# A change to a kernel

A Trainium2 kernel in raw Bass. Each change is traced through the code before it is run; then its result is given, and at the end why.

## The inputs

From the reference program:

~~~python
D_MODEL = 1024
BATCH = 1
SEQ = 256
DEPTH = 1
CTX_LEN = 256
GRID_W = 64
A_HEADS = 4
A_DK = 128
A_DV = 128
A_KW = A_HEADS * A_DK
A_VW = A_HEADS * A_DV
A_CHUNK = 64
B_GROUPS = 4
B_GW = 128
B_W = B_GROUPS * B_GW
B_CHUNK = 2 * GRID_W
D_FF = -(-8 * D_MODEL // (3 * 256)) * 256
N_MOD = 6
EPS = 1e-6
CTX_STATE_COLS = 2 * A_KW + A_VW
SPLIT_IDX = (A_KW, 2 * A_KW, 2 * A_KW + A_VW, 3 * A_KW + A_VW, 3 * A_KW + 2 * A_VW,
             3 * A_KW + 2 * A_VW + B_W, 3 * A_KW + 2 * A_VW + 2 * B_W,
             3 * A_KW + 2 * A_VW + 2 * B_W + D_MODEL)
IN_COLS = 3 * A_KW + 2 * A_VW + 2 * B_W + 2 * D_MODEL
DEPTH_2 = 2
GLA_HEADS = 4
GLA_DK = 128
GLA_DV = 256
GLA_GATE_RANK = 16
GLA_GATE_TAU = 16.0
GLA_CHUNK = 64
GLA_PROJ = GLA_HEADS * (2 * GLA_DK + 2 * GLA_DV) + GLA_GATE_RANK
SWA_HEADS = 16
SWA_KV_HEADS = 4
SWA_GROUP = SWA_HEADS // SWA_KV_HEADS
SWA_HEAD_DIM = 64
SWA_WINDOW = 128
SWA_BLOCK = 128
ROT_DIM = SWA_HEAD_DIM // 4
ROPE_THETA = 500000.0
def setup_inputs(seed=0):
    out = dict(first_inputs(seed))
    for name, value in second_inputs(seed + 1).items():
        if name != "x":
            out[name + "_2"] = value
    return out
def setup_inputs(seed=0):
    import zlib
    import numpy as np
    out = dict(_drawn_inputs(seed))
    spreads = {}
    factors = {'ctx': 6.684,
     'c_ctx': 8.0,
     'b_mod': 3.808,
     'g_norm_a': 3.344,
     'ln_v_g': 5.54,
     'ln_v_b': 8.0,
     'b_s': 3.652,
     'norm_g_2': 3.778,
     'gla_b_g2_2': 4.394,
     'gla_norm_g_2': 7.933,
     'kv_mod_b_2': 6.692,
     'kv_norm_g_2': 8.0,
     'swa_sinks_2': 64.0,
     'final_norm_g_2': 8.841}
    for name, (base, spread) in spreads.items():
        noise = np.random.default_rng([zlib.crc32(name.encode()), seed]).standard_normal(out[name].shape)
        drawn = base * np.exp(spread * noise) if base else spread * noise
        out[name] = __import__('jax').numpy.asarray(drawn.astype(out[name].dtype))
    for name, factor in factors.items():
        out[name] = (out[name] * factor).astype(out[name].dtype)
    return out
~~~

## The kernel

This version passes the check below. Parts that the changes do not touch are left out, as marked.

~~~python
from contextlib import ExitStack
import numpy as np
from concourse import bass, mybir
D, T, P, KT = 1024, 256, 128, 8
FF = 2816
FT = FF // P
HEADS, CHUNK, NCH = 4, 64, 4
RING = 4
SLOT = 2048
EXPERTS, PH, TOPK = 16384, 8, 16
EPS = 1e-6
PAIRS = EXPERTS // (2 * P)
# ... lines 13 to 28 left out
class Counts:
    def __init__(self, sems):
        self.sems = sems
# ... lines 32 to 34 left out
        return n if self.i is None or name not in self.rates else n + self.i * self.rates[name]
    def skip(self, name, n):
        self.seen[name] = self.seen.get(name, 0) + n
# ... lines 38 to 68 left out
def build(nc, a, out):
    f32, u32, i32 = mybir.dt.float32, mybir.dt.uint32, mybir.dt.int32
    ALU, ACT, AX = mybir.AluOpType, mybir.ActivationFunctionType, mybir.AxisListType
    MUL, ADD, SUB = ALU.mult, ALU.add, ALU.subtract
    ctx = ExitStack()
    with ctx:
# ... lines 75 to 79 left out
        H = sb("H", [P, KT, 2 * T])
        ring_at = nc.sbuf_base
        ring = sb("ring", [P, RING, SLOT])
        xT = sb("xT", [P, KT, T])
        f32r = mybir.dt.float32r
        h_split = nc.alloc_sbuf_tensor_at("h_split", [P, 2, KT, T], f32r, offset=h_at)
# ... lines 86 to 93 left out
        modc = sb("modc", [P, 64])
        kvm = sb("kvm", [P, 16])
        cact = sb("cact", [P, 24])
        gain = sb("gain", [P, 2, 8])
# ... lines 98 to 100 left out
        macc = sb("macc", [P, 3, T])
        arena_at = nc.sbuf_base
# ... lines 103 to 107 left out
        def slot(n):
            return ring[:, n % RING, :]
# ... lines 110 to 116 left out
        def kt(ap, k=KT):
            return ap.rearrange("p (k t) -> p k t", k=k)
        hT = H[:, :, :].rearrange("p k t -> p (k t)")[:, 0:KT * T].rearrange("p (k t) -> p k t", k=KT)
        hT2 = H[:, :, :].rearrange("p k t -> p (k t)")[:, KT * T:2 * KT * T].rearrange("p (k t) -> p k t", k=KT)
        Hc, Hx = H[:, :, 0:T], H[:, :, T:2 * T]
        ident, ones, iota = C("ident"), C("ones"), C("iota")
        BK = [ctx.enter_context(nc.psum_tensor(f"bank{i}", [P, 512], f32)) for i in range(8)]
        NAMES = (["consts_in", "x_in", "ctx_in", "mix_in", "sub_in", "wgl_in", "pos_in", "wg2_in", "cact", "act_step", "dve_step",
                  "mod_acc", "mod_v", "mod_turn", "mod_bank", "proj", "turn", "bank4", "bank5", "sq", "ms", "var", "std", "h",
                  "q_hi", "q_lo", "hi", "split", "lb", "gate", "gates_f", "logf", "expo", "exps", "lin_in",
                  "scores", "masked", "dstate", "state", "o_sum", "o_bank0", "o_bank1", "osq", "oms", "ovar", "ostd",
                  "o_done", "wctx", "s0", "s0_in", "vln", "sgu", "merged", "rows", "y_out", "out_done", "trig",
# ... lines 129 to 135 stand in the diff
        M1 = cut([("fg0", 2048), ("fg1", 2048), ("cum0", 2048), ("cum1", 2048),
                  ("qi0", 1024), ("qi1", 1024), ("ki0", 1024), ("ki1", 1024), ("qd0", 1024), ("qd1", 1024),
                  ("kd0", 1024), ("kd1", 1024), ("tA", 1024), ("tB", 1024), ("q", 1024), ("og", 1024), ("u", 1024),
                  ("vN", 2048), ("vS", 1024), ("sc", 1024), ("kN", 512), ("St", 1536), ("S0", 1024),
                  ("oT", 1024), ("dec", 32), ("stat", 32)] + MIX_SIZES)
        mix_in = arena[:, 31808 - 2048:31808 - 2048 + 2560]
# ... lines 142 to 147 stand in the diff
        wd_split = nc.alloc_sbuf_tensor_at("wd_split", [P, 2, 2, SLOT], f32r, offset=arena_at + 4 * (after_m2 + 2 * FT * T))
        M3 = cut([("cum0", 1024), ("qi0", 1024), ("ki0", 1024), ("kd0", 1024), ("tA", 1024), ("q", 1024), ("k", 1024),
# ... lines 150 to 155 stand in the diff
                    ("cand2", 512), ("cv", 128), ("ci", 128), ("ca", 128), ("cb", 128), ("caf", 128), ("cbf", 128),
                    ("sel", 768), ("eq", 2048), ("hP", 2048)]
        M5_AT = 32768 - sum(n for _, n in M5_SIZES)
        M5 = cut([("gated", M5_AT)] + M5_SIZES)
        G = arena[:, :].rearrange("p (i t) -> p i t", i=P)
# ... lines 161 to 168 left out
        hP = M5["hP"].rearrange("p (k t) -> p k t", k=KT)
# ... lines 170 to 187 left out
        SECTIONS = ([(a["w_mod"], 1, "mod_v" if n in OWN else "mod_acc", 1) for n in range(8)]
# ... lines 189 to 199 left out
                    + [(a["gla_qk"], 1, "proj", 2), (a["kv_mod"], 1, "mod_acc", 1)] * 4
                    + [(a["gla_v"], 1, "proj", 2), (a["kv_mod"], 1, "mod_acc", 1)] * 4
                    + [(a["gla_og"], 4, "proj", 2), (a["gla_out"], 4, "proj", 2)]
                    + peer_sections(0)
# ... lines 204 to 216 stand in the diff
                QUERY.append(range(n, n + panels))
            n += panels if signal is not None else 0
        LOADS_BEFORE, PROJ_BEFORE, loads, n = [], [], [0, 0], 0
        projs = 0
        for _, panels, signal, per in SECTIONS:
# ... lines 222 to 252 left out
        def _(sync):
# ... lines 254 to 257 left out
            sync.dma_start(xT[:, :, :], a["xT"]).then_inc(sems["x_in"], 16)
# ... lines 259 to 326 left out
        def _(pe):
            e = Counts(sems)
            mm = pe.matmul
            panel = [0]
            def next_panel():
                n = panel[0]
                pe.wait_ge(sems[f"loaded{n % RING}"], e.more(f"loaded{n % RING}", 16))
                panel[0] += 1
                return slot(n)
            def ring_bank():
                b = 4 + e.tile % 2
                if e.refill(f"bank{b}"):
                    pe.wait_ge(sems[f"bank{b}"], e.freed(f"bank{b}"))
                e.tile += 1
                return BK[b]
# ... lines 342 to 348 left out
                    pe.wait_ge(sems["mod_row"], len(done))
# ... lines 350 to 371 left out
                        pe.wait_ge(sems["mod_row"], q - 2)
# ... lines 373 to 375 left out
                own_turned(1).then_inc(sems["mod_cols"], 1)
# ... lines 377 to 382 left out
            def mod_between(n):
                while between["turned"] < between["summed"]:
                    m = between["turned"]
                    pe.wait_ge(sems["mod_acc"], e.more("mod_acc"))
                    for j in range(2):
                        c = (between["first"] + m) * 2 + j
                        last = mm(BK[6][:, c:c + 1], macc[:, m % 2, j * P:(j + 1) * P], ones[:, 0:1], start=True, stop=True)
                    last.then_inc(sems["mod_turn"], 1)
                    between["turned"] += 1
                between["summed"] += n
                for _ in range(n):
                    e.skip(f"loaded{panel[0] % RING}", 16)
                    panel[0] += 1
# ... lines 396 to 403 left out
            def fresh(k, blocks=1, name="h"):
                pe.wait_ge(sems[name], e.more(name, blocks))
            def proj_cols(panels, rhs, width, ks=KT, tiles=2, cols=P, first=False, name="h"):
                for n in range(panels):
                    w = next_panel().rearrange("p (k c) -> p k c", k=ks)
                    for j in range(tiles):
                        bank = ring_bank()
                        for k in range(ks):
                            if first and n == 0 and j == 0:
                                fresh(k, int(first), name)
                            last = mm(bank[:, 0:width], w[:, k, j * P:(j + 1) * P], rhs(k), start=(k == 0), stop=(k == ks - 1))
                        last.then_inc(sems["proj"], 1)
            def proj_rows(panels, lhs, tts):
                for _ in range(panels):
                    w = next_panel().rearrange("p (k c) -> p k c", k=KT)
                    for tt in range(tts):
                        bank = ring_bank()
                        for k in range(KT):
                            last = mm(bank[:, 0:2 * P], lhs(k, tt), w[:, k, :], start=(k == 0), stop=(k == KT - 1))
                        last.then_inc(sems["proj"], 1)
# ... lines 424 to 535 left out
                    last.then_inc(sems["proj"], 1)
# ... lines 537 to 557 left out
                            last.then_inc(sems["proj"], 1)
# ... lines 559 to 647 left out
            def x_tiles(n):
                for _ in range(n):
# ... lines 650 to 654 left out
                    for k in range(KT):
                        half = slice(m % 2 * P, m % 2 * P + P)
# ... lines 657 to 660 left out
                    last.then_inc(sems["proj"], 1)
# ... lines 662 to 675 left out
                    last.then_inc(sems["s0"], 1)
# ... lines 677 to 715 left out
            pe.wait_ge(sems["o_done"], e.more("o_done"))
            oT = kt(M1["oT"], 4)
# ... lines 718 to 732 left out
            def up(p):
                w = wd_split[:, p % 2, :, :].rearrange("p s (k c) -> p s k c", k=KT)
                banks = []
                def part(j, a_, b_, first, last_one):
# ... lines 737 to 744 left out
                        last.then_inc(sems["proj"], 1)
                pe.wait_ge(sems["up_hi"], 2 * p + 2)
                if p == 0:
                    pe.wait_ge(sems["up_lo"], 1)
# ... lines 749 to 758 left out
                            pe.wait_ge(sems["up_lo"], p + 1)
# ... lines 760 to 766 left out
            def down(n, j, d, a_, b_):
# ... lines 768 to 773 left out
                pe.wait_ge(sems["hf_lo"], n + 1)
                for j in range(2):
                    pe.wait_ge(sems["wd_hi"], 2 * n + j + 1)
                    for a_, b_ in ((0, 0), (0, 1), (1, 0)):
                        if a_ == 1:
                            pe.wait_ge(sems["wd_lo"], 2 * n + j + 1)
# ... lines 780 to 785 left out
            pe.wait_ge(sems["hf_lo"], FT // 2)
            pe.wait_ge(sems["wd_hi"], FT)
            pe.wait_ge(sems["wd_lo"], FT)
            for d in range(KT):
# ... lines 790 to 792 left out
                if d % 2:
                    last.then_inc(sems["down"] if d < 7 else sems["rows"], 1)
            for k in range(KT):
# ... lines 796 to 798 left out
                    pe.wait_ge(sems["var"], e.freed("var"))
                mm(BK[7][:, 0:T], ones, hT[:, k, :], start=(k == 0), stop=(k == KT - 1), skip_group_check=True)
# ... lines 801 to 810 stand in the diff
            for h in range(HEADS):
# ... lines 812 to 834 stand in the diff
            pe.wait_ge(sems["lin_in"], e.more("lin_in"))
# ... lines 836 to 848 left out
                lin_out(M3, h, 1, 2, v3, None)
# ... lines 850 to 857 stand in the diff
            kq_panel = [None]
            def kq_tile(m, h):
                if m % 2 == 0:
                    kq_panel[0] = next_panel().rearrange("p (k c) -> p k c", k=KT)
# ... lines 862 to 866 left out
                last.then_inc(sems["proj"], 1)
            def rot(n, back):
                pe.wait_ge(*e.tile_out(back))
                src = kS[:, n, :] if n < 4 else qS[:, n - 4, :]
# ... lines 871 to 881 left out
                last.then_inc(sems["proj"], 1)
# ... lines 883 to 894 left out
                    pe.wait_ge(sems["att_sfree"], e.more("att_sfree"))
# ... lines 896 to 942 left out
        def _(act):
            e = Counts(sems)
            A = act.activation
            def evac(name, dst, func, width=T, split=None, **kw):
# ... lines 947 to 949 left out
                src = BK[b][:, 0:width]
# ... lines 951 to 962 stand in the diff
            def norm(src, dst, shift, name=None):
                squares(src, dst, name)
                std_root()
                if shift is not None:
                    for k in range(KT):
                        act.wait_ge(sems["hs"], e.more("hs"))
                        A(dst[:, k, :], dst[:, k, :], ACT.Identity, bias=modc[:, shift + k:shift + k + 1]).then_inc(sems["h"], 1)
# ... lines 970 to 978 left out
            def lin_copy(m, h, E):
                oT, osq = kt(m["oT"], 4 * E), kt(m["osq"] if E == 2 else m["tA"], 4 * E)
                act.wait_ge(sems["o_sum"], e.more("o_sum"))
                src = BK[2 + h % 2][:, 0:E * T].rearrange("p (x t) -> p x t", x=E)
                A(oT[:, h * E:(h + 1) * E, :], src, ACT.Copy)
                A(osq[:, h * E:(h + 1) * E, :], src, ACT.Square).then_inc(sems[f"o_bank{h % 2}"], 1)
            def lin_root(root_buf):
                act.wait_ge(sems["ovar"], e.more("ovar"))
                A(root_buf, root_buf, ACT.Sqrt).then_inc(sems["ostd"], 1)
            def peer(l, scale_col, shift):
                def hi_q(h):
                    m = QUERY[l][h]
                    act.wait_ge(sems[f"loaded{m % RING}"], 16 * (m // RING + 1 + (PAIRS * l if m % RING < 2 else 0)))
# ... lines 992 to 1002 stand in the diff
                    A(h_split[:, 0, k, :], hP[:, k, :], ACT.Identity, bias=modc[:, shift + k:shift + k + 1]).then_inc(sems["h"], 1)
# ... lines 1004 to 1006 left out
                def hi(b):
                    r, j = b // 2 % 2, b % 2
                    if j == 0:
                        act.wait_ge(sems[f"loaded{r}"], e.more(f"loaded{r}", 16))
                    return r, j
                def hi_u(b):
                    r, j = hi(b)
                    A(t_split[:, 1 - j, 0, :].rearrange("p (k c) -> p k c", k=KT),
                      ring[:, r, :].rearrange("p (k j c) -> p j k c", k=KT, j=2)[:, j], ACT.Copy).then_inc(sems["hi"], 1)
# ... lines 1016 to 1060 left out
                        act.wait_ge(sems["proj"], done + b - 1)
# ... lines 1062 to 1116 left out
                    act.wait_ge(sems["hs"], e.more("hs"))
# ... lines 1118 to 1125 left out
                act.wait_ge(sems["cums"], e.more("cums"))
# ... lines 1127 to 1129 left out
                last.then_inc(sems["wexp"], 1)
# ... lines 1131 to 1194 left out
            act.wait_ge(sems["vvar"], e.more("vvar"))
# ... lines 1196 to 1199 left out
            e.tiles("proj", 16)
            def hi_up(p):
                m = UP[p]
                act.wait_ge(sems[f"loaded{m % RING}"], 16 * (m // RING + 1))
                for j in range(2):
                    half = slice(j * D, (j + 1) * D)
                    A(wd_split[:, p % 2, 0, half], slot(m)[:, half], ACT.Copy).then_inc(sems["up_hi"], 1)
# ... lines 1207 to 1212 left out
                act.wait_ge(sems["hs"], e.more("hs"))
# ... lines 1214 to 1216 left out
            def hf_hi(n):
                A(hf_split[:, 0, 2 * n:2 * n + 2, :], hf[:, 2 * n:2 * n + 2, :], ACT.Copy).then_inc(sems["hf_hi"], 1)
            def hi_down(n):
                m = DOWN[n]
                act.wait_ge(sems[f"loaded{m % RING}"], 16 * (m // RING + 1))
                for j in range(2):
                    half = slice(j * D, (j + 1) * D)
                    A(wd_split[:, n % 2, 0, half], slot(m)[:, half], ACT.Copy).then_inc(sems["wd_hi"], 1)
# ... lines 1225 to 1234 left out
                e.tiles("proj", 2)
                act.wait_ge(sems["proj"], e.seen["proj"])
# ... lines 1237 to 1243 left out
            hf_hi(FT // 2 - 1)
            for n in range(2, FT // 2):
# ... lines 1246 to 1251 stand in the diff
                A(hT2[:, k, :], xT[:, k, :], ACT.Square, scale=V("g_final")[:, k:k + 1]).then_inc(sems["sq"], 1)
# ... lines 1253 to 1261 stand in the diff
            A(M3["glT"][0:16, :], BK[evac_gl][0:16, 0:T], ACT.Copy).then_inc(sems[f"bank{evac_gl}"], 1)
            zA, zB = kt(M3["zA"], 4), kt(M3["zB"], 4)
# ... lines 1264 to 1267 left out
            A(M3["zB"], M3["zA"], ACT.Abs).then_inc(sems["act_step"], 1)
            act.wait_ge(sems["act_step"], e.stepped())
            A(M3["zB"], M3["zB"], ACT.Exp, scale=-1.0).then_inc(sems["act_step"], 1)
            act.wait_ge(sems["act_step"], e.stepped())
# ... lines 1272 to 1277 stand in the diff
            A(M3["ki0"], M3["cum0"], ACT.Exp, scale=-tau)
            A(M3["kd0"], M3["tA"], ACT.Exp, scale=tau)
            A(M3["dec"][:, 0:16].rearrange("p (h c) -> p h c", h=4), chunks(M3["cum0"])[:, :, :, CHUNK - 1], ACT.Exp,
# ... lines 1281 to 1294 stand in the diff
            for h in range(HEADS):
                if h + 1 < HEADS:
                    lin_turned(M3, h + 1, 1)
                    if h < 2:
                        og_tiles(1)
                lin_copy(M3, h, 2)
# ... lines 1301 to 1306 stand in the diff
            def shifts(dst, cols):
                for k in range(KT):
                    act.wait_ge(sems["hs"], e.more("hs"))
                    A(dst[:, k, :], dst[:, k, :], ACT.Identity, bias=cols[:, k:k + 1]).then_inc(sems["h"], 1)
            shifts(hT, kvm)
            for g in range(4):
                evac("proj", kt(M4["kS"], 4)[:, g, :], ACT.Copy)
                if g == 0:
                    act.wait_ge(sems["trig"], e.more("trig"))
                    A(M4["sinT"], M4["ang"][:, 0:T], ACT.Sin)
                    A(M4["cosT"], M4["ang"][:, T:2 * T], ACT.Sin, scale=-1.0, bias=C("half_pi")).then_inc(sems["rope_in"], 1)
# ... lines 1318 to 1364 left out
        def _(dve):
            e = Counts(sems)
            TT, TS, STT = dve.tensor_tensor, dve.tensor_scalar, dve.scalar_tensor_tensor
# ... lines 1368 to 1372 left out
            panel = [0]
# ... lines 1374 to 1379 left out
                    dve.tensor_copy(mod_rows[0:2, n * 2 * P:(n + 1) * 2 * P], BK[q % 4][0:2, 0:2 * P]).then_inc(sems["mod_row"], 1)
# ... lines 1381 to 1407 left out
                dve.wait_ge(sems["mod_cols"], 1)
# ... lines 1409 to 1413 left out
            def mod_between(n, c_col):
                for _ in range(n):
                    r, m = panel[0] % RING, mods[0]
                    panel[0] += 1
                    dve.wait_ge(sems[f"loaded{r}"], e.more(f"loaded{r}", 16))
                    w = ring[:, r, :].rearrange("p (k c) -> p k c", k=KT)
                    if m > 1:
                        dve.wait_ge(sems["mod_turn"], m - 1)
                    mods[0] += 1
                    acc = macc[:, m % 2, :]
                    TS(acc, w[:, 0, :], cact[:, c_col:c_col + 1], None, MUL).then_inc(sems["dve_step"], 1)
                    dve.wait_ge(sems["dve_step"], e.stepped())
                    for k in range(1, KT):
                        ins = STT(acc, w[:, k, :], cact[:, c_col + k:c_col + k + 1], acc, MUL, ADD)
                        if k < KT - 1:
                            ins.then_inc(sems["dve_step"], 1)
                            dve.wait_ge(sems["dve_step"], e.stepped())
                    ins.then_inc(sems["mod_acc"], 1)
# ... lines 1432 to 1445 left out
            def norm(src, dst, g, shift):
# ... lines 1447 to 1451 left out
                for k in range(KT):
                    ins = STT(dst[:, k, :], src[:, k, :], g[:, k:k + 1], nrm[:, 0, :], MUL, MUL)
                    if shift:
                        ins.then_inc(sems["hs"], 1)
                if not shift:
                    ins.then_inc(sems["h"], KT)
            def residual(name, gate, mods_behind=(), also={}):
                for k in range(KT):
                    bank, free = ring_tile(name)
                    STT(xT[:, k, :], bank[:, 0:T], modc[:, gate + k:gate + k + 1], xT[:, k, :], MUL, ADD).then_inc(free, 1)
                    if k in mods_behind:
                        used(1)
                        mod_between(1, 16)
                    if k in also:
# ... lines 1466 to 1472 stand in the diff
                    dve.wait_ge(sems["scores"], e.more("scores"))
                    if h >= 2:
                        dve.wait_ge(sems["o_sum"], lins[0] + h - 1)
                    for d in range(dirs):
                        for hf in range(2):
                            rows, cols = slice(64 * hf, 64 * hf + 64), slice(64 * hf, 64 * hf + 64)
                            src = BK[h % 2][:, :].rearrange("p (q n) -> p q n", q=4)
                            ins = dve.copy_predicated(sc[rows, h % 2, 2 * d:2 * d + 2, cols],
                                                      masks[rows, d, :, :], src[rows, 2 * d:2 * d + 2, cols])
                    ins.then_inc(sems["masked"], 1)
                    for d in range(dirs):
                        dve.wait_ge(sems["dstate"], e.more("dstate"))
                        for r in range(3):
                            c = r if d == 0 else NCH - 1 - r
                            dec = m["dec"][:, d * 16 + h * 4 + c:d * 16 + h * 4 + c + 1]
                            b, col = BK[6 + c % 2], c // 2 * E * P
                            before = s0(d, h) if r == 0 else state(m, h, d, r - 1, dirs, E)
                            if before is None:
                                ins = dve.tensor_copy(state(m, h, d, r, dirs, E), b[:, col:col + E * P])
                            else:
                                ins = STT(state(m, h, d, r, dirs, E), before, dec, b[:, col:col + E * P], MUL, ADD)
                            if r < 2:
# ... lines 1495 to 1500 stand in the diff
                dve.wait_ge(sems["oms"], e.more("oms"))
                for pair in range(2):
                    ins = TS(root_buf[:, pair * 512:(pair + 1) * 512], BK[pair][:, :], 1.0 / dv, EPS, MUL, ADD)
                ins.then_inc(sems["ovar"], 1)
                dve.wait_ge(sems["ostd"], e.more("ostd"))
                dve.reciprocal(root_buf, root_buf).then_inc(sems["dve_step"], 1)
                dve.wait_ge(sems["dve_step"], e.stepped())
            def normed(root_buf, dv):
                oT = kt(M1["oT"], 4)
                roots(root_buf, dv)
                for h in range(HEADS):
                    ins = STT(oT[:, h, :], oT[:, h, :], V("g_norm_a")[:, 0:1], root_buf[:, h * T:(h + 1) * T], MUL, MUL)
# ... lines 1513 to 1518 stand in the diff
                    dve.wait_ge(*og_out[b])
                    STT(oT[:, b, :], oT[:, b, :], V("gla_norm_g")[:, b % 2:b % 2 + 1], og[:, b, :], MUL, MUL).then_inc(sems["dve_step"], 1)
# ... lines 1521 to 1525 left out
                roots(root_buf, dv)
                for b in range(8):
# ... lines 1528 to 1533 stand in the diff
                norm(xT, hP, gain[:, 0, :], True)
                for k in range(KT):
                    dve.wait_ge(sems["h"], H_PEER[l] * KT + k + 1)
                    STT(h_split[:, 1, k, :], hP[:, k, :], modc[:, 24 + k:25 + k], h_split[:, 0, k, :].bitcast(f32), ADD, SUB
                        ).then_inc(sems["h_lo"], 1)
# ... lines 1539 to 1574 left out
                def rank(tt, name, k):
# ... lines 1576 to 1604 left out
                    elif name == "where":
                        half, part = k // 3, k % 3
# ... lines 1607 to 1635 left out
                def gate(g, blocks):
                    dve.wait_ge(sems["g_store"], GROUPS * l + g + 1)
                    part = G[:, 0:blocks, 4 * g:4 * g + 4]
                    TT(part, part, BK[6 + g % 2][:, :].rearrange("p (t i) -> p i t", t=4)[:, 0:blocks, :], MUL
                       ).then_inc(sems["g_gate"], 1)
                def mix(b):
# ... lines 1642 to 1645 left out
                    part = arena[:, b * T:b * T + n]
# ... lines 1647 to 1659 left out
                e.tiles("proj", 16)
# ... lines 1661 to 1666 left out
                        e.tiles("proj", 1)
# ... lines 1668 to 1745 left out
                STT(Hc[:, k, :], ctxT[:, k, :], gain[:, 1, k:k + 1], macc[:, 0, :], MUL, MUL).then_inc(sems["hs"], 1)
                ins = STT(Hx[:, k, :], xT[:, k, :], gain[:, 0, k:k + 1], nrm[:, 0, :], MUL, MUL)
                ins.then_inc(sems["hs"], 1)
            dve.wait_ge(sems["hs"], 2 * KT)
# ... lines 1750 to 1762 left out
                ins.then_inc(sems["cums"], 1)
                TS(fg[d], fg[d], -1.0, 1.0, MUL, ADD).then_inc(sems["dve_step"], 1)
                dve.wait_ge(sems["cums"], d + 1)
# ... lines 1766 to 1777 left out
            e.tiles("proj", 4)
# ... lines 1779 to 1786 left out
            e.tiles("proj", 4)
# ... lines 1788 to 1794 left out
                dve.wait_ge(sems["wexp"], e.more("wexp"))
# ... lines 1796 to 1809 left out
                dve.wait_ge(sems["s0"], e.more("s0"))
                dve.tensor_copy(S0[:, d, :, :], BK[3 + 4 * (1 - d)][:, :].rearrange("p (h n) -> p h n", h=4)).then_inc(sems["s0_in"], 1)
            e.tiles("proj", 8)
            for _ in range(4):
                e.tiles("turn", 1)
                e.tiles("proj", 1)
# ... lines 1816 to 1831 left out
                e.tiles("proj", 1)
            e.tiles("proj", 4 + 4)
            e.tiles("turn", 6)
            v_out = e.tile_out()
            e.tiles("proj", 4 + 8)
# ... lines 1837 to 1846 left out
            TS(stat[:, 12:14], stat[:, 7:10:2], EPS, None, ADD).then_inc(sems["vvar"], 1)
            dve.wait_ge(sems["vstd"], e.more("vstd"))
# ... lines 1849 to 1869 left out
            e.tiles("proj", 4)
# ... lines 1871 to 1876 left out
                bank, free = ring_tile("proj")
# ... lines 1878 to 1882 left out
                bank, free = ring_tile("proj")
# ... lines 1884 to 1891 left out
            def lo_up(p):
                for j in range(2):
                    half = slice(j * D, (j + 1) * D)
                    dve.wait_ge(sems["up_hi"], 2 * p + j + 1)
                    ins = TT(wd_split[:, p % 2, 1, half], slot(UP[p])[:, half], wd_split[:, p % 2, 0, half].bitcast(f32), SUB)
                ins.then_inc(sems["up_lo"], 1)
# ... lines 1898 to 1904 left out
                    ).then_inc(sems["h_lo"], 1)
            hf = kt(M2["hf"], FT)
            sil = M2["sil"].rearrange("p (b j t) -> p b j t", b=2, j=2)
            def hf_lo(n):
                dve.wait_ge(sems["hf_hi"], n + 1)
                part = slice(2 * n, 2 * n + 2)
                TT(hf_split[:, 1, part, :], hf[:, part, :], hf_split[:, 0, part, :].bitcast(f32), SUB).then_inc(sems["hf_lo"], 1)
            def lo_down(n):
                for j in range(2):
                    half = slice(j * D, (j + 1) * D)
                    dve.wait_ge(sems["wd_hi"], 2 * n + j + 1)
                    TT(wd_split[:, n % 2, 1, half], slot(DOWN[n])[:, half], wd_split[:, n % 2, 0, half].bitcast(f32), SUB
                       ).then_inc(sems["wd_lo"], 1)
            for n in range(FT // 2):
                e.tiles("proj", 2)
# ... lines 1920 to 1927 left out
                    bank, free = ring_tile("proj")
# ... lines 1929 to 1943 left out
            for k in range(KT):
                if k % 2 == 0:
                    dve.wait_ge(*((sems["down"], k // 2 + 1) if k < 6 else (sems["rows"], FT // 2)))
                STT(xT[:, k, :], BK[k // 2][:, k % 2 * T:(k % 2 + 1) * T], modc[:, 40 + k:41 + k], xT[:, k, :], MUL, ADD
                    ).then_inc(sems["x_new"], 1)
            dve.wait_ge(sems["x_new"], KT)
            mod_out(0, 48, V("mod_b_2")[:, 0:48])
            STT(gain[:, 0, :], modc[:, 8:16], 1.0, V("norm_g_2")[:, 0:8], ADD, MUL).then_inc(sems["modulated"], 1)
            dve.wait_ge(sems["modulated"], 1)
            TT(gain[:, 0, :], gain[:, 0, :], V("g_final"), MUL).then_inc(sems["dve_step"], 1)
            dve.wait_ge(sems["dve_step"], e.stepped())
            dve.wait_ge(sems["ms"], e.more("ms"))
            TS(nrm[:, 0, :], BK[7][:, 0:T], 1.0 / D, EPS, MUL, ADD).then_inc(sems["dve_step"], 1)
            dve.wait_ge(sems["dve_step"], e.stepped())
            STT(nrm[:, 1, :], nrm[:, 0, :], float(EPS * D), BK[7][:, T:2 * T], MUL, ADD).then_inc(sems["var"], 1)
            dve.wait_ge(sems["std"], e.more("std"))
# ... lines 1960 to 1966 stand in the diff
            for k in range(KT):
                ins = STT(xT[:, k, :], xT[:, k, :], V("g_final")[:, k:k + 1], nrm[:, 0, :], MUL, MUL)
# ... lines 1969 to 1971 left out
            dve.wait_ge(sems["zln"], e.more("zln"))
            STT(M3["cum0"], M3["zA"], 0.0, M3["zB"], ALU.min, SUB).then_inc(sems["dve_step"], 1)
# ... lines 1974 to 1979 left out
            x4 = chunks(M3["cum0"])
            TT(chunks(M3["tA"]), x4[:, :, :, CHUNK - 1:CHUNK].broadcast_to([P, 4, NCH, CHUNK]), x4, SUB).then_inc(sems["expo"], 1)
# ... lines 1982 to 1987 stand in the diff
            dve.wait_ge(*e.tile_out())
            dve.wait_ge(sems["exps"], e.more("exps"))
            TT(M3["qi0"], M3["qi0"], M3["q"], MUL)
# ... lines 1991 to 1998 stand in the diff
            og_out = []
            for turns, tiles in ((1, 1), (1, 1), (1, 1), (1, 1), (0, 4)):
                e.tiles("turn", turns)
# ... lines 2002 to 2009 stand in the diff
            STT(gain[:, 1, :], modc[:, 8:16], 1.0, V("norm_g_2")[:, 16:24], ADD, MUL)
            STT(gain[:, 0, :], kvm[:, 8:16], 1.0, V("kv_norm_g"), ADD, MUL).then_inc(sems["modulated"], 1)
            dve.wait_ge(sems["modulated"], 2)
# ... lines 2013 to 2035 left out
                STT(hT2[:, k, :], xT[:, k, :], gain[:, 1, k:k + 1], nrm[:, 0, :], MUL, MUL).then_inc(sems["hs"], 1)
            kS, qS, tR = kt(M4["kS"], 4), kt(M4["qS"], 8), M4["tR"].rearrange("p (b t) -> p b t", b=2)
            def rope(n):
                dst = kS[:, n, :] if n < 4 else qS[:, n - 4, :]
# ... lines 2040 to 2047 left out
            e.tiles("proj", 1)
            for n in range(3):
                e.tiles("proj", 1)
                rope(n)
            e.tiles("proj", 1)
            rope(3)
            e.tiles("proj", 1)
# ... lines 2055 to 2068 left out
                dve.wait_ge(sems["att_sfree"], h + 1)
# ... lines 2070 to 2086 left out
                    e.tiles("proj", 1)
# ... lines 2088 to 2101 left out
        def _(pool):
            e = Counts(sems)
            pool.dma_start(subT, a["subT"][0]).then_inc(sems["sub_in"], 16)
            pool.wait_ge(sems["modulated"], 1)
            pool.dma_start(wgl, a["gla_gl"]).then_inc(sems["wgl_in"], 16)
            pool.dma_start(M3["wg2"][0:16, :], a["gla_wg2"]).then_inc(sems["wg2_in"], 16)
            def lo_q(l, h):
                for j in range(2):
                    half = slice(j * D, (j + 1) * D)
# ... lines 2111 to 2118 left out
            pool.wait_ge(sems["modulated"], 2)
# ... lines 2120 to 2204 left out
~~~

## The check

Each version is built for the chip and then run in the instruction-level simulator with its race detector on. The run must end, and the outputs must be finite and agree with the reference within bounds. A version can fail by a data race, a semaphore race, a deadlock, NaN or inf, wrong values, a read of memory that it has not written, or a refusal by the build. The simulator fills memory that was never written with NaN and refuses most reads of bytes that still belong to an earlier tile.

## Change 1, to the kernel above

~~~diff
--- before.py
+++ after.py
@@ -129,7 +129,7 @@
                   "roped", "rope_in", "att_s", "att_max", "att_exp", "att_p", "att_o", "att_bank0", "att_bank1",
                   "peer_sm", "peer_ex", "routes", "ranked", "rank_bank0", "rank_bank1", "rank_bank2", "rank_bank3",
                   "p2", "p2_act", "square", "g_mm", "g_gate", "g_store", "negated", "mixed", "w_hi", "w_ready", "w_free0", "vpad",
-                  "mod_row", "mod_cols", "att_sfree", "hs", "vvar", "vstd", "modulated", "wexp", "cums", "zln", "up_hi", "up_lo", "h_lo", "hf_hi", "hf_lo", "wd_hi", "wd_lo", "down", "x_new", "xstd", "mod_in0", "mod_in1"]
+                  "mod_row", "mod_cols", "att_sfree", "hs", "vvar", "vstd", "modulated", "wexp", "cums", "zln", "up_hi", "up_lo", "h_lo", "hf_hi", "hf_lo", "wd_hi", "wd_lo", "down", "x_new", "xstd", "gla_hi", "gla_lo", "wgl_hi", "wgl_lo", "o_hi", "o_lo", "mod_in0", "mod_in1"]
                  + [f"loaded{i}" for i in range(RING)])
         sems = {n: ctx.enter_context(nc.semaphore(n)) for n in NAMES}
         block = ctx.enter_context(nc.Block())
@@ -142,6 +142,7 @@
         W_ = {0: M1["St"][:, 0:1024], 1: M1["oT"]}
         mod_rows = M1["fg0"]
         own_sums = M1["fg1"][:, 0:1024].rearrange("p (n s c) -> p n s c", n=2, s=2)
+        ring_lo = nc.alloc_sbuf_tensor_at("ring_lo", [P, RING, SLOT], f32r, offset=ring_at)
         M2 = cut([("hf", FT * T), ("sil", 1024)])
         after_m2 = FT * T + 1024
         hf_split = nc.alloc_sbuf_tensor_at("hf_split", [P, 2, FT, T], f32r, offset=arena_at + 4 * after_m2)
@@ -150,6 +151,10 @@
                   ("og", 2048), ("vN", 2048), ("sc", 1024), ("kN", 512), ("St", 1536), ("oT", 2048), ("dec", 32),
                   ("glT", 256), ("zA", 1024), ("zB", 1024), ("wg2", 512), ("osq", 2048), ("wgl", 128)])
         wgl = M3["wgl"].rearrange("p (k r) -> p k r", k=8)
+        g_hi = nc.alloc_sbuf_tensor_at("g_hi", [P, 2, SLOT], f32r, offset=arena_at + 4 * 26112)
+        wgl_split = nc.alloc_sbuf_tensor_at("wgl_split", [P, 2, KT, 16], f32r, offset=arena_at + 4 * 30208)
+        o_hi = nc.alloc_sbuf_tensor_at("o_hi", [P, KT, T], f32r, offset=arena_at + 4 * 9216)
+        o_lo = nc.alloc_sbuf_tensor_at("o_lo", [P, KT, T], f32r, offset=arena_at + 4 * 14336)
         M4 = cut([("kS", 1024), ("vS", 512), ("vP", 2048), ("cosT", 256), ("sinT", 256), ("qS", 2048), ("tR", 512),
                   ("sS", 768), ("pS", 768), ("pT", 768), ("oS", 2048), ("am", 64), ("ang", 1024), ("pos", 256), ("band", 384)])
         M5_SIZES = [("sm", 64), ("qT", 4096), ("s2", 256), ("topv", 512), ("topi", 512), ("topif", 256), ("cand", 512),
@@ -204,13 +209,17 @@
                     + [(a["kv_k"], 2, "proj", 2), (a["kv_v"], 1, "proj", 2),
                        (a["swa_q"], 4, "proj", 2), (a["swa_out"], 4, "proj", 2)]
                     + peer_sections(1))
-        UP, DOWN, n = [], [], 0
+        GLA_DRAM = [a[name] for name in ("gla_qk", "gla_v", "gla_og", "gla_out")]
+        GLA, UP, DOWN, n = [], [], [], 0
         for dram, panels, signal, _ in SECTIONS:
+            if dram in GLA_DRAM:
+                GLA += range(n, n + panels)
             if dram is a["w_up"]:
                 UP += range(n, n + panels)
             if dram is a["w_down"]:
                 DOWN += range(n, n + panels)
             n += panels if signal is not None else 0
+        GL_H = 3
         QUERY, n = [], 0
         for _, panels, signal, _ in SECTIONS:
             if signal == "q_lo":
@@ -801,10 +810,16 @@
                 last = mm(BK[7][:, T:2 * T], ones, hT2[:, k, :], start=False, stop=(k == KT - 1), skip_group_check=True)
             last.then_inc(sems["ms"], 1)
             pe.wait_ge(sems["wgl_in"], e.more("wgl_in", 16))
+            pe.wait_ge(sems["wgl_hi"], 1)
             bank = ring_bank()
-            for k in range(KT):
-                fresh(k)
-                last = mm(bank[0:16, 0:T], wgl[:, k, :], hT[:, k, :], start=(k == 0), stop=(k == KT - 1))
+            for a_, b_ in ((0, 0), (1, 0), (0, 1)):
+                if a_ == 1:
+                    pe.wait_ge(sems["wgl_lo"], 1)
+                for k in range(KT):
+                    if a_ == 0:
+                        fresh(k, 1, "h_lo" if b_ else "h")
+                    last = mm(bank[0:16, 0:T], wgl_split[:, a_, k, :], h_split[:, b_, k, :],
+                              start=(a_ == b_ == k == 0), stop=(b_ == 1 and k == KT - 1))
             last.then_inc(sems["turn"], 1)
             pe.wait_ge(sems["wg2_in"], e.more("wg2_in", 16))
             pe.wait_ge(*e.tile_out())
@@ -812,23 +827,38 @@
                 bank = ring_bank()
                 mm(bank[:, 0:T], M3["wg2"][0:16, h * P:(h + 1) * P], M3["glT"][0:16, :], start=True, stop=True).then_inc(sems["turn"], 1)
             mod_start(0)
-            for _ in range(4):
-                proj_cols(1, lambda k: hT[:, k, :], T)
+            def gla_tile(p, j):
+                if j == 0:
+                    pe.wait_ge(sems["gla_hi"], 2 * p + 2)
+                    e.skip(f"loaded{panel[0] % RING}", 16)
+                    panel[0] += 1
+                wh = g_hi[:, p % 2, :].rearrange("p (k c) -> p k c", k=KT)
+                wl = ring_lo[:, GLA[p] % RING, :].rearrange("p (k c) -> p k c", k=KT)
+                part = slice(j * P, (j + 1) * P)
+                bank = ring_bank()
+                for w, b_ in ((wh, 0), (wh, 1), (wl, 0)):
+                    if w is wl and j == 0:
+                        pe.wait_ge(sems["gla_lo"], p + 1)
+                    for k in range(KT):
+                        if p == 12 and j == 0 and w is wh:
+                            fresh(k, 1, "o_lo" if b_ else "o_hi")
+                        if p < 4 or 8 <= p < 12:
+                            lhs, rhs = w[:, k, part], h_split[:, b_, k, :]
+                        elif p < 8:
+                            lhs, rhs = h_split[:, b_, k, part], w[:, k, :]
+                        else:
+                            lhs, rhs = w[:, k, part], (o_lo if b_ else o_hi)[:, k, :]
+                        last = mm(bank[:, 0:T], lhs, rhs, start=(w is wh and b_ == k == 0), stop=(w is wl and k == KT - 1))
+                last.then_inc(sems["proj"], 1)
+            for p in range(8):
+                for j in range(2):
+                    gla_tile(p, j)
                 mod_between(1)
-            for _ in range(4):
-                proj_rows(1, lambda k, tt: hT[:, k, tt * P:(tt + 1) * P], 2)
-                mod_between(1)
-            og_panel = [None, 0]
+            og_now = [0]
             def og_tiles(n):
                 for _ in range(n):
-                    j = og_panel[1] % 2
-                    if j == 0:
-                        og_panel[0] = next_panel().rearrange("p (k c) -> p k c", k=KT)
-                    bank = ring_bank()
-                    for k in range(KT):
-                        last = mm(bank[:, 0:T], og_panel[0][:, k, j * P:(j + 1) * P], hT[:, k, :], start=(k == 0), stop=(k == KT - 1))
-                    last.then_inc(sems["proj"], 1)
-                    og_panel[1] += 1
+                    gla_tile(8 + og_now[0] // 2, og_now[0] % 2)
+                    og_now[0] += 1
             vN3 = M3["vN"].rearrange("p (t n) -> p t n", t=2)
             def v3(tt, h):
                 return vN3[:, tt, h * 2 * P:(h + 1) * 2 * P]
@@ -850,8 +880,9 @@
             og_tiles(1)
             lin_squares(M3, 2)
             og_tiles(4)
-            o8 = kt(M3["oT"], 8)
-            proj_cols(4, lambda k: o8[:, k, :], T, first=True, name="o_done")
+            for p in range(12, 16):
+                for j in range(2):
+                    gla_tile(p, j)
             peer(0)
             norm(hT)
             kS, qS = kt(M4["kS"], 4), kt(M4["qS"], 8)
@@ -951,12 +982,20 @@
                 if split:
                     src = src.rearrange("p (t n) -> p t n", t=split)
                 A(dst, src, func, **kw).then_inc(sems[f"bank{b}"], 1)
-            def squares(src, dst, name):
+            def squares(src, dst, name, behind={}):
                 for k in range(KT):
                     if name:
                         e.tiles(name, 1)
                         act.wait_ge(*e.tile_out())
                     A(dst[:, k, :], src[:, k, :], ACT.Square).then_inc(sems["sq"], 1)
+                    if k in behind:
+                        behind[k]()
+            def hi_g(p):
+                m = GLA[p]
+                act.wait_ge(sems[f"loaded{m % RING}"], 16 * (m // RING + 1))
+                for j in range(2):
+                    half = slice(j * D, (j + 1) * D)
+                    A(g_hi[:, p % 2, half], slot(m)[:, half], ACT.Copy).then_inc(sems["gla_hi"], 1)
             def std_root():
                 act.wait_ge(sems["var"], e.more("var"))
                 A(nrm[:, 1, :], nrm[:, 0, :], ACT.Sqrt).then_inc(sems["std"], 1)
@@ -992,11 +1031,19 @@
                     for j in range(2):
                         half = slice(j * D, (j + 1) * D)
                         A(q_split[:, h % 2, 0, half], slot(m)[:, half], ACT.Copy).then_inc(sems["q_hi"], 1)
+                def split_14():
+                    hi_g(14)
+                    hi_q(0)
+                def split_15():
+                    hi_g(15)
+                    hi_q(1)
                 if l == 0:
                     act.wait_ge(sems["o_done"], 1 + 8)
-                hi_q(0)
-                hi_q(1)
-                squares(xT, hP, "proj")
+                    squares(xT, hP, "proj", {1: split_14, 3: split_15})
+                else:
+                    hi_q(0)
+                    hi_q(1)
+                    squares(xT, hP, "proj")
                 std_root()
                 for k in range(KT):
                     act.wait_ge(sems["hs"], e.more("hs"))
@@ -1246,6 +1293,7 @@
                 act.wait_ge(sems["rows"], n - 1)
                 hi_down(n)
             e.skip("rows", FT // 2)
+            hi_g(0)
             for k in range(KT):
                 act.wait_ge(sems["x_new"], k + 1)
                 A(hT[:, k, :], xT[:, k, :], ACT.Square)
@@ -1253,9 +1301,12 @@
             act.wait_ge(sems["var"], e.more("var"))
             A(nrm[:, 1, :], nrm[:, 1, :], ACT.Sqrt, scale=1.0 / D).then_inc(sems["std"], 1)
             A(nrm[:, 0, :], nrm[:, 0, :], ACT.Sqrt).then_inc(sems["xstd"], 1)
+            act.wait_ge(sems["wgl_in"], 16)
+            A(wgl_split[:, 0, :, :], wgl, ACT.Copy).then_inc(sems["wgl_hi"], 1)
             for k in range(KT):
                 act.wait_ge(sems["hs"], e.more("hs"))
-                A(hT[:, k, :], hT[:, k, :], ACT.Identity, bias=modc[:, k:k + 1]).then_inc(sems["h"], 1)
+                A(h_split[:, 0, k, :], hT2[:, k, :], ACT.Identity, bias=modc[:, k:k + 1]).then_inc(sems["h"], 1)
+            hi_g(1)
             evac_gl = 4 + e.tile % 2
             e.tile += 1
             act.wait_ge(sems["turn"], e.more("turn"))
@@ -1272,6 +1323,8 @@
             A(M3["zB"], M3["zB"], ACT.Ln, bias=ones[:, 0:1]).then_inc(sems["zln"], 1)
             for h in range(4):
                 evac("proj", kt(M3["q"], 4)[:, h, :], ACT.Copy, scale=float(P) ** -0.5)
+                if h % 2:
+                    hi_g(2 + h // 2)
             act.wait_ge(sems["expo"], e.more("expo"))
             tau = 1.0 / 16.0
             A(M3["qi0"], M3["cum0"], ACT.Exp, scale=tau)
@@ -1281,14 +1334,19 @@
               scale=tau).then_inc(sems["exps"], 1)
             for h in range(4):
                 evac("proj", kt(M3["k"], 4)[:, h, :], ACT.Copy)
+                if h % 2:
+                    hi_g(4 + h // 2)
             vN3 = M3["vN"].rearrange("p (t n) -> p t n", t=2)
             for c in range(4):
                 for tt in range(2):
                     evac("proj", vN3[:, tt, c * 2 * P:(c + 1) * 2 * P], ACT.Copy)
+                hi_g(6 + c)
             og_now = [0]
             def og_tiles(n):
                 for _ in range(n):
                     evac("proj", kt(M3["og"], 8)[:, og_now[0], :], ACT.Silu)
+                    if og_now[0] % 2 and og_now[0] < 7:
+                        hi_g(10 + og_now[0] // 2)
                     og_now[0] += 1
             lin_turned(M3, 0, 1)
             og_tiles(1)
@@ -1301,6 +1359,10 @@
             og_tiles(1)
             lin_root(M3["zA"])
             og_tiles(4)
+            for b in range(KT):
+                act.wait_ge(sems["o_done"], 1 + b + 1)
+                A(o_hi[:, b, :], kt(M3["oT"], 8)[:, b, :], ACT.Copy).then_inc(sems["o_hi"], 1)
+            hi_g(13)
             peer(0, 32, 24)
             squares(xT, hT, "turn")
             std_root()
@@ -1466,7 +1528,7 @@
                         also[k]()
                 dve.wait_ge(*e.tile_out())
             lins = [0, 0]
-            def lin(m, dirs, E, root_buf, dv, s0, last_steps):
+            def lin(m, dirs, E, root_buf, dv, s0, last_steps, behind=None):
                 sc = m["sc"].rearrange("p (b q n) -> p b q n", b=2, q=4)
                 oT = kt(m["oT"], 4 * E)
                 for h in range(HEADS):
@@ -1495,6 +1557,8 @@
                                 ins.then_inc(sems["dve_step"], 1)
                                 dve.wait_ge(sems["dve_step"], e.stepped())
                         ins.then_inc(sems["state"], 1)
+                    if behind is not None:
+                        behind(h)
                 lins[0] += HEADS
                 last_steps(root_buf, dv)
             def roots(root_buf, dv):
@@ -1513,6 +1577,15 @@
                 ins.then_inc(sems["dve_step"], 1)
                 dve.wait_ge(sems["dve_step"], e.stepped())
                 TT(M1["oT"], M1["oT"], M1["og"], MUL).then_inc(sems["o_done"], 1)
+            def lo_g(p):
+                for j in range(2):
+                    half = slice(j * D, (j + 1) * D)
+                    dve.wait_ge(sems["gla_hi"], 2 * p + j + 1)
+                    ins = TT(ring_lo[:, GLA[p] % RING, half], slot(GLA[p])[:, half], g_hi[:, p % 2, half].bitcast(f32), SUB)
+                ins.then_inc(sems["gla_lo"], 1)
+            def o_rest(b):
+                dve.wait_ge(sems["o_hi"], b + 1)
+                TT(o_lo[:, b, :], kt(M3["oT"], 8)[:, b, :], o_hi[:, b, :].bitcast(f32), SUB).then_inc(sems["o_lo"], 1)
             def gated(root_buf, dv):
                 oT, og = kt(M3["oT"], 8), kt(M3["og"], 8)
                 def gate_block(b):
@@ -1528,6 +1601,12 @@
                     if b >= 4:
                         dve.wait_ge(sems["dve_step"], gate_block(b))
                     TT(oT[:, b, :], oT[:, b, :], root_buf[:, b // 2 * T:(b // 2 + 1) * T], MUL).then_inc(sems["o_done"], 1)
+                    if b == 1:
+                        lo_g(12)
+                    if b:
+                        o_rest(b - 1)
+                o_rest(7)
+                lo_g(13)
             iota16 = iota[:, 0:16].unsqueeze(1).broadcast_to([P, P, 16])
             def peer(l):
                 make_gain(0, 32, V("norm_g_2")[:, (2 * l + 1) * 8:(2 * l + 2) * 8])
@@ -1960,7 +2039,14 @@
             dve.reciprocal(macc[:, 2, :], nrm[:, 1, :]).then_inc(sems["dve_step"], 1)
             dve.wait_ge(sems["dve_step"], e.stepped())
             for k in range(KT):
-                STT(hT[:, k, :], xT[:, k, :], gain[:, 0, k:k + 1], macc[:, 2, :], MUL, MUL).then_inc(sems["hs"], 1)
+                STT(hT2[:, k, :], xT[:, k, :], gain[:, 0, k:k + 1], macc[:, 2, :], MUL, MUL).then_inc(sems["hs"], 1)
+            dve.wait_ge(sems["wgl_hi"], 1)
+            TT(wgl_split[:, 1, :, :], wgl, wgl_split[:, 0, :, :].bitcast(f32), SUB).then_inc(sems["wgl_lo"], 1)
+            for k in range(KT):
+                dve.wait_ge(sems["h"], GL_H * KT + k + 1)
+                STT(h_split[:, 1, k, :], hT2[:, k, :], modc[:, k:k + 1], h_split[:, 0, k, :].bitcast(f32), ADD, SUB
+                    ).then_inc(sems["h_lo"], 1)
+            lo_g(0)
             dve.wait_ge(sems["xstd"], 1)
             dve.reciprocal(nrm[:, 0, :], nrm[:, 0, :]).then_inc(sems["dve_step"], 1)
             dve.wait_ge(sems["dve_step"], e.stepped())
@@ -1982,6 +2068,7 @@
             dve.memset(M3["sc"], 0.0).then_inc(sems["dve_step"], 1)
             dve.wait_ge(sems["dve_step"], e.stepped())
             for n in range(4):
+                lo_g(n + 1)
                 used(1)
                 mod_between(1, 16)
             e.tiles("proj", 8)
@@ -1991,8 +2078,10 @@
             TT(M3["ki0"], M3["ki0"], M3["k"], MUL)
             TT(M3["kd0"], M3["kd0"], M3["k"], MUL).then_inc(sems["lin_in"], 1)
             for n in range(4):
+                lo_g(n + 5)
                 used(1)
                 mod_between(1, 16)
+            lo_g(9)
             mod_out(0, 16, V("kv_mod_b"), dst=kvm)
             used(4)
             e.tiles("proj", 8)
@@ -2002,8 +2091,13 @@
                 for _ in range(tiles):
                     e.tiles("proj", 1)
                     og_out.append(e.tile_out())
-            lin(M3, 1, 2, M3["zA"], 2 * P, lambda d, h: None, gated)
-            residual("proj", 16)
+            def behind_gated(h):
+                if h == 0:
+                    lo_g(10)
+                if h == 3:
+                    lo_g(11)
+            lin(M3, 1, 2, M3["zA"], 2 * P, lambda d, h: None, gated, behind_gated)
+            residual("proj", 16, also={1: lambda: lo_g(14), 3: lambda: lo_g(15)})
             used(4)
             peer(0)
             mod_out(0, 48, V("mod_b_2")[:, 48:96])
~~~

### Trace

1. Hunks in order.
- Six semaphores are added: gla_hi, gla_lo, wgl_hi, wgl_lo, o_hi, o_lo.
- `ring_lo` is an f32r alias over `ring`.
- `g_hi`, `wgl_split`, `o_hi`, `o_lo` are placed at arena words 26112, 30208, 9216, 14336.
- `GLA` collects 16 panel indices; `GL_H = 3`.
- PE: the gate matmul becomes three passes; `gla_tile` replaces the panel loops, `og_tiles` and the output projection.
- ACT: `hi_g(0..15)`, the `wgl_hi` copy, `h_split[:, 0]` built from `hT2`, the o_hi copies, and `hi_q(0)`/`hi_q(1)` moved inside `squares`.
- DVE: `lo_g(0..15)`, `o_rest`, the wgl and h remainders, and hooks in `lin` and `residual`.

2. Space. M3 sums to cum0 0, qi0 1024, ki0 2048, kd0 3072, tA 4096, q 5120, k 6144, og 7168, vN 9216, sc 11264, kN 12288, St 12800, oT 14336, dec 16384, glT 16416, zA 16672, zB 17696, wg2 18720, osq 19232, wgl 21280 to 21408. So `o_hi` is vN exactly and `o_lo` is oT exactly. M2 ends at 6656, hf_split at 17920, wd_split at 26112. `g_hi` begins there and ends at 30208; `wgl_split` ends at 30464. M5 sums to 12352, so it starts at 20416, with cand at 26112, eq at 28672 and hP at 30720. Hence hP clears wgl_split, and g_hi overlaps only cand through eq.

3. Does `h_split` clash with its source? Both cover H: half 0 is hT, half 1 is hT2. DVE writes hT2[k] and increments hs; ACT reads hT2[k], writes h_split[0][k] and increments h. DVE then waits `GL_H * KT + k + 1` and overwrites hT2[k] in place. The old squares in hT and hT2 were read by PE before `ms`, on which DVE waited. For GL_H, `fresh(k, int(first), name)` allows two blocks per k, and the context and x norms write Hc and Hx, which suggests 16; the MLP adds 8. That makes 24, but the increments of the first two norms are left out.

4. Gate matmul. Passes run (0,0), (1,0), (0,1). `start=(a_==b_==k==0)` holds once; stop holds once at b_=1, k=7. h is waited on in pass one, wgl_lo at pass two, h_lo in pass three. ACT waits wgl_in 16 before copying; DVE waits wgl_hi before subtracting. DVE's hs loop precedes that wait, so neither queue closes a cycle. The output is 16 partitions by 256 fp32, within one bank. Whether the PE's h_lo count from the MLP goes through `e.more` is left out.

5. First trips of the panel loop. Let base = GLA[0]; GLA[1] = base+2, GLA[2] = base+4, with mod panels between. hi_g(0) and hi_g(1) run early, lo_g(0) before the xstd wait. Panel 0 waits gla_hi 2, then gla_lo 1. After q tiles 0 and 1 are evacuated ACT does hi_g(2) into slot 0. Could PE or DVE still read that slot? PE's proj for both tiles precedes the evacuation, and PE waited `gla_lo` p+1, so lo_g(0) is finished too.

6. Ring reload. lo_g(p) overwrites the ring slot. Reload is gated on proj counts, still two per panel, and PE waits gla_lo before reading `wl`, so a reload follows both the ACT read and the DVE write. The PE skips 16 on loaded for each panel, the same count as next_panel took.

7. Middle trip for a cycle. DVE's n=3 trip does lo_g(4), needing hi_g(4), after k tile 1, thus panel 2 finished. Panel 2 needs lo_g(2), done at n=1. ACT's `expo` wait is met before DVE's loop. Panel base+8 follows mod 3, whose slot needs mod 1, also finished at n=1. PE's `mod_between` after p=2 wants mod_acc 2, met. In the second loop lo_g(5) needs panel 3, lo_g(6) panel 4, lo_g(7) panel 5, lo_g(8) panel 6; each remainder was made at least two trips earlier. lo_g(9) needs panel 7 and the slot of mod 6 (base+13), done. No cycle follows.

8. Gate tiles. ACT's og order is 0 before the loop, 1 and 2 at h=0,1, 3 after it, then lin_root, then 4..7. hi_g(10) follows og 1, hi_g(11) og 3, hi_g(12) og 5. DVE's lo_g(10) after head 0 needs only og 1, panel 8, prepared before lin. lo_g(11) after head 3 needs og 3, which on ACT comes behind lin_copy of head 3; DVE has already signalled that head's masked and state. `ovar` comes after, and ACT reaches lin_root after hi_g(11). That order is consistent.

9. Last part. At b=1 DVE waits for hi_g(12); ACT reaches it after lin_root and og 5, and ostd was already given. ACT then loops o_hi[b] on o_done b+2; DVE gives o_done b before waiting o_hi b. `o_rest` subtracts in place at the same words, so no neighbour is damaged. PE's p=12 reads o_hi and o_lo under `fresh`, then waits gla_lo 13. vN's PE reads precede o_sum, oms and o_done, so the o_hi write is ordered.

10. hi_g(13) follows all og evacuations, so slot 1 (panel 11) is free. Residual k=0,1 consume panel 12; ACT's square of k=1 waits for that tile, then hi_g(14), for which DVE's lo_g(14) waits. k=3 does the same with panel 15. hi_q(0) needs base+24, the slot of panel 12, already released; hi_q(1) needs panel 13, released at k=3. Had they stayed in front of squares, hi_g(14) would still have been reachable, since neither waits on it.

11. Does hi_q overwrite o_hi? q_split's address is left out. Its indexing implies 8192 words; the old code wrote it while PE still read oT at 14336 and its results go to qT at 20480, so inside the arena below M5 it would lie below 14336. An overlap with 9216 to 11264 cannot be excluded from printed lines, nor shown. The first cand..eq writes come from DVE after its residual has consumed panel 15, so g_hi is safe.

12. Operands. f32r is written by ACT Copy or Identity and by DVE TT or STT, as for wd_split; bitcast reads sit in SBUF. VectorE and ScalarE may write SBUF; in `gla_tile` TensorE reads f32r pairs, 128 by 128 stationary and 128 by 256 moving. For same-engine read-after-write the Trainium skill's VectorE page asks for a semaphore; o_rest and the h_lo loop have one through ACT.

13. Weighing. No printed line yields a race or a cycle. The riskiest access is the in-place `ring_lo` write with the slot's reload, closed by `pe.wait_ge(sems["gla_lo"], p + 1)` before the proj increment. Residual risks are the hidden q_split address and the hidden h_lo counts, either giving a race. A pass is forecast.

Verdict before the run: it passes the check (chance of passing: 75 in 100).

### Result

The version passed the check. It also gave the right result on a Trainium2 chip.

## Why change 1 passed

A near version read memory that it had not written, or went out of bounds:

~~~text
RuntimeError: Attempt to read data for sbuf tensor ring_lo_53 (id: 25) accessed memory that's potentially conflicting with
  - ring (line 76, 
~~~

From that version to this one:

~~~diff
--- before.py
+++ after.py
@@ -2069,6 +2069,5 @@
             dve.wait_ge(sems["dve_step"], e.stepped())
             for n in range(4):
-                if n:
-                    lo_g(n + 1)
+                lo_g(n + 1)
                 used(1)
                 mod_between(1, 16)
~~~

The easiest place to break was the link between the order of the `lo_g` calls and the count that the PE waits for. `ring_lo` lies over `ring`, so each reloaded slot holds raw weights until `lo_g` rewrites it as the remainder. The PE guards its read with `pe.wait_ge(sems["gla_lo"], p + 1)`. That is only a count: it means "panel p is rewritten" because every panel from 0 to 15 gets exactly one call, in order. `lo_g(0)` comes first; the first mod loop's `lo_g(n + 1)` makes 1 to 4, `lo_g(n + 5)` makes 5 to 8, and 9 to 15 follow singly.

The near version put `if n:` before that call, so `lo_g(1)` was missing. Panel 1 then waits for `gla_lo` 2, which `lo_g(2)` supplies from a different slot; `lo_g(2)` needs only panel 0's two evacuated tiles, so no wait blocks there; with 15 calls in all, only panel 15's wait for `gla_lo` 16 would never be met, and the refused read comes before it. The PE reads panel 1's slot as `ring_lo` while its bytes belong to the load into `ring`. The message names exactly those two tensors; panel 1 is the likely read, as the message does not name the panel. The counting rule comes from the code, the refusal from the message. On a chip (not run) that read would use full weights where the remainder belongs.

The trace in hindsight. The forecast was right. Step 6, taken up again in step 13, decided it: the `gla_lo` wait stands between the in-place rewrite and the PE's read. Step 7 ran seven of the sixteen calls that feed the count, but never listed `lo_g(1)`, the one the near version lacks, nor said that a missing call lets a later panel satisfy the wait. Step 3's count of 24 and step 4's `h_lo` count rested on left-out increments and waits, and step 11's place for `q_split` was a guess. The simulator pass reports no race or wrong value from any of the three on the run made; the right result on the chip agrees.

To carry over. When remainders are written in place over a load ring and the reader waits on a running count, list the producer calls and check that each panel gets exactly one, in order, since a skipped call lets a later panel's increment meet the wait.
